# A change to a kernel

A Trainium2 kernel in raw Bass. Each change is traced through the code before it is run; then its result is given, and at the end why.

## The inputs

From the reference program:

~~~python
D_MODEL = 1024
BATCH = 1
SEQ = 1024
DEPTH = 1
MIX_WIDTH = D_MODEL
CONV_WIDTH = MIX_WIDTH // 2
CONV_GROUPS = 8
CONV_K = 3
RET_WIDTH = MIX_WIDTH - CONV_WIDTH
RET_HEADS = 4
RET_HEAD_DIM = RET_WIDTH // RET_HEADS
RET_CHUNK = 128
ROPE_BASE = 10000.0
D_FF = 4 * D_MODEL
NORM_EPS = 1e-6
IN_COLS = 3 * CONV_WIDTH + 4 * RET_WIDTH
DEPTH_2 = 2
N_MIXERS = 2
CONV_K_2 = 4
EPS = 1e-6
M_INNER = 2 * D_MODEL
M_HEADS = 4
M_DV = M_INNER // M_HEADS
M_DK = M_DV // 2
M_CHUNK = 64
R_WIDTH = 3 * D_MODEL // 2
R_BLOCKS = 8
R_BS = R_WIDTH // R_BLOCKS
LRU_C = 8.0
N_A = (DEPTH_2 + 1) // 2
N_B = DEPTH_2 // 2
_drawn_inputs = setup_inputs
def setup_inputs(seed=0):
    out = dict(first_inputs(seed))
    for name, value in second_inputs(seed + 1).items():
        if name != "x":
            out[name + "_2"] = value
    return out
def setup_inputs(seed=0):
    import zlib
    import numpy as np
    out = dict(_drawn_inputs(seed))
    spreads = {}
    factors = {'m_b_i_2': 64.0,
     'm_skip_2': 3.599,
     'r_b_a_2': 39.77,
     'r_b_x_2': 23.819,
     'm_norm_w_2': 3.074}
    for name, (base, spread) in spreads.items():
        noise = np.random.default_rng([zlib.crc32(name.encode()), seed]).standard_normal(out[name].shape)
        drawn = base * np.exp(spread * noise) if base else spread * noise
        out[name] = __import__('jax').numpy.asarray(drawn.astype(out[name].dtype))
    for name, factor in factors.items():
        out[name] = (out[name] * factor).astype(out[name].dtype)
    return out
~~~

## The kernel

This version passes the check below. Parts that the changes do not touch are left out, as marked.

~~~python
from contextlib import ExitStack
import concourse.bass as bass
from concourse import mybir
F32 = mybir.dt.float32
F32R = mybir.dt.float32r
ACT = mybir.ActivationFunctionType
ALU = mybir.AluOpType
ds = bass.ds
P = 128
D = 1024
S = 1024
KT = D // P
HALF = 512
# ... lines 14 to 16 left out
CHUNK = 128
CONSTS = 9 * 16
NCH = S // CHUNK
RET_COL = 1536
FF_BLOCKS = 8
M_HEADS = 4
M_INNER = 2048
MT = M_INNER // P
DV = 512
DK = 256
VT = DV // P
KK = DK // P
ROWS = M_HEADS * NCH
R_WIDTH = 1536
R_TILES = R_WIDTH // P
R_PAIRS = 4
# ... lines 33 to 54 left out
    at, out = 0, {}
# ... lines 56 to 59 left out
UNIT0, UNITS = first_of(2)
# ... lines 61 to 65 left out
def slot_uses(first, per, i, k):
    return first // 2 + (per // 2) * i + k // 2
VEC = [("n1g", KT), ("n2g", KT), ("n3g", KT), ("n4g", KT), ("n5g", KT), ("n6g", KT),
       ("cnw", 3 * CONV_TILES), ("cng", CONV_TILES), ("rng", RET_HEADS), ("zeta", RET_HEADS),
       ("chunk_decay", RET_HEADS), ("mcw", 4 * MT), ("mcb", MT), ("mnw", MT), ("msk", MT),
       ("rcw", 4 * R_TILES), ("rcb", R_TILES), ("rba", R_TILES), ("rbx", R_TILES),
       ("lam", R_TILES)]
VEC_AT = {}
VEC_N = 0
for _name, _n in VEC:
# ... lines 76 to 85 stand in the diff
def from1(n):
    return n + 1
def from16(n):
    return n + 16
def build(nc, d):
    ctx = ExitStack()
    with ctx:
        def dram(name, shape):
            return nc.dram_tensor(name, shape, F32, kind="Internal").ap()
        by_name = {}
# ... lines 96 to 106 left out
        o_kept = dram("o_kept", (MT, P, S))
        zn_kept = dram("zn_kept", (MT, P, S))
        zs_kept = dram("zs_kept", (MT, P, S))
# ... lines 110 to 130 left out
        raw = keep("w_raw", [P, 2, 1024])
        wh = keep("w_hi", [P, 2, 1024], F32R)
        wl = keep("w_lo", [P, 2, 1024], F32R)
        ident = keep("ident", [P, P])
        identr = keep("identr", [P, P], F32R)
        ones = keep("ones", [P, P])
        eps = keep("eps", [P, 1])
        zero = keep("zero", [P, 1])
        onesr = keep("onesr", [P, 4], F32R)
# ... lines 140 to 187 left out
        GXh = put("m_x_hi", [P, VT, S], F32R)
        GXl = put("m_x_lo", [P, VT, S], F32R)
        Vh = put("m_v_hi", [P, NCH, DV], F32R)
        Vl = put("m_v_lo", [P, NCH, DV], F32R)
        Mqh = put("m_q_hi", [P, KK, S], F32R)
        Mql = put("m_q_lo", [P, KK, S], F32R)
        Mkh = put("m_k_hi", [P, KK, S], F32R)
        Mkl = put("m_k_lo", [P, KK, S], F32R)
        Cf = put("m_c", [P, KK, 514])
        Ch = put("m_c_hi", [P, KK, 514], F32R)
        Cl = put("m_c_lo", [P, KK, 514], F32R)
        negmask = put("negmask", [P, P])
        cols = put("cols", [P, 5, ROWS])
        hc = put("head_cols", [P, 6, NCH])
        dlb = put("dlb", [P, ROWS])
        num = put("m_num", [P, DV])
        dcol = put("m_dcol", [P, 8])
        bst = put("m_bst", [P, 8])
        mst = put("m_mst", [P, 4])
        c_at = [U_AT - 2 * 4 * S, U_AT - 4 * S]
        Msh = place("m_s_hi", [P, S], F32R, at=c_at[0])[0]
        Msl = place("m_s_lo", [P, S], F32R, at=c_at[1])[0]
        ab_at = U_AT - 4 * 4 * S
        t1 = place("m_t1", [P, DV], F32, at=ab_at)[0]
        hh = place("m_hh", [P, DV], F32, at=ab_at + 2048)[0]
        yy = place("m_y", [P, DV], F32, at=ab_at + 4096)[0]
        och = put("m_och", [P, VT, CHUNK])
        znc = put("m_znc", [P, VT, CHUNK])
        zsc = put("m_zsc", [P, VT, CHUNK])
# ... lines 217 to 225 left out
        gone = put("gone", [ROWS, P])
# ... lines 227 to 237 left out
        PJ = ctx.enter_context(nc.psum_tensor("proj", [P, 2, 1024], F32))
        AX = ctx.enter_context(nc.psum_tensor("aux", [P, 2, 1024], F32))
        consts = sem("consts")
        consts_r = sem("consts_r")
        w_loaded = [sem("w_loaded0"), sem("w_loaded1")]
        w_rounded = sem("w_rounded")
        w_split = [sem("w_split0"), sem("w_split1")]
        w_used = [sem("w_used0"), sem("w_used1")]
# ... lines 246 to 260 left out
        g_ready = sem("g_ready")
        x_scaled = sem("x_scaled")
        def use(phase, i, k):
            return slot_uses(UNIT0[phase], UNITS_OF[phase], i, k)
# ... lines 265 to 268 left out
        NORMS = ["norm1", "norm2", "norm3", "norm4", "norm5", "norm6"]
        GAINS = dict(norm1="n1g", norm2="n2g", norm3="n3g", norm4="n4g", norm5="n5g", norm6="n6g")
        SOURCE = dict(norm1=("read", 0, 0), norm2=("conv_down", 0, 0), norm3=("ffn", FF_BLOCKS - 1, 4),
                      norm5=("mlstm", M_HEADS - 1, 8), norm6=("lru", R_PAIRS - 1, 12))
# ... lines 273 to 290 left out
        c = sems("c_pad c_0 c_1 c_2 c_y c_sq c_rstd c_n")
        f_sq = sem("f_sq")
        m = sems("m_pad m_c0 m_c1 m_c2 m_conv m_xc m_zn m_zs st_xm st_xc st_zn st_zs st_o "
# ... lines 294 to 302 left out
        def _(sp):
            for t in range(8):
                if t >= 2:
                    sp.wait_ge(pj_full[t % 2], t // 2)
                sp.dma_start((B, C)[t % 2][:, :], d["x"][t * P:(t + 1) * P, :]) \
                    .then_inc(xt_loaded[t % 2], 16)
            def load(phase, i, k, src, width):
                n = use(phase, i, k)
                sp.wait_ge(w_split[k % 2], from1(n))
                dst = raw[:, k % 2, :].rearrange("p (t n) -> p t n", n=width)[:, 0:src.shape[1], 0:src.shape[2]]
                sp.dma_start(dst, src).then_inc(w_loaded[k % 2], 16)
# ... lines 314 to 319 left out
            sp.wait_ge(x_spilled, 16)
            sp.wait_ge(g_ready, GREADY["ret"] + RET_HEADS)
            sp.dma_start(X[:, :, :], x_kept).then_inc(x_back, 16)
# ... lines 323 to 334 left out
            with sp.Fori(0, MT // 2) as i:
                for jj in range(2):
                    for k in range(3):
                        load("inner", i, jj * 3 + k, m_in[:, :, ds(i * 256 + (k * M_INNER + jj * P), P)], P)
            with sp.Fori(0, M_HEADS) as i:
                for k in range(2):
                    load("mlstm", i, k, m_v[:, ds(i * VT + 2 * k, 2), :], DV)
                for kept, q in ((xm_kept, 0), (xc_kept, 1)):
                    for t in range(VT):
                        u = 4 * q + t
                        if u >= 2:
                            sp.wait_ge(h["h_xsplit"], 8 * i + u - 1)
                        elif u == 0:
                            for s in ("st_xm", "st_xc", "st_zn", "st_zs", "st_o"):
                                sp.wait_ge(m[s], from16(16 * MT))
                            sp.wait_ge(h["h_done"], from1(NCH * i))
                        sp.dma_start((A, B)[t % 2][:, :], kept[ds(i * VT + t, 1), :, :].rearrange("a p s -> (a p) s")) \
                            .then_inc(h["h_x%d" % (t % 2)], 16)
                load("mlstm", i, 2, m_q[:, ds(i * VT, VT), :], DK)
# ... lines 354 to 365 stand in the diff
                for k in range(3):
                    load("lru", i, k, r_in[:, :, ds(i * 384 + k * P, P)], P)
                for k, w in ((3, d["gate_a"]), (4, d["gate_x"])):
                    load("lru", i, k, w[ds(i, 1), :, :].rearrange("a p (t n) -> (a p) t n", n=P), P)
                for k in range(3):
                    load("lru", i, 5 + k, r_in[:, :, ds(i * 384 + (R_WIDTH + k * P), P)], P)
                load_down("lru", i, 8, r_out, i * RT, RT)
            for t in range(8):
                sp.wait_ge(pj_free[t % 2], tile("write", 0, t) + 1)
                sp.dma_start(d["out"][t * P:(t + 1) * P, :], (B, C)[t % 2][:, :]).then_inc(out_stored[t % 2], 16)
            for s in out_stored:
                sp.wait_ge(s, 64)
        @block.gpsimd
# ... lines 379 to 393 stand in the diff
            mm = nc.tensor.matmul
            def mm3(out, lh, ll, rh, rl, start, stop, closes=None):
                first = mm(out, lh, rh, start=start, stop=False)
                if closes is not None:
                    first.then_inc(w_used[closes], 1)
                mm(out, lh, rl, start=False, stop=False)
                return mm(out, ll, rh, start=False, stop=stop)
            def start_unit(phase, i, k):
                pe.wait_ge(w_split[k % 2], from1(use(phase, i, k) + 1))
            def start_tile(phase, i, k):
# ... lines 404 to 406 left out
            def project(phase, i, k, p, xh, xl, kts, width, col, waits=None, closes=True):
                s = k % 2
                start_tile(phase, i, p)
                for kt in range(kts):
                    if waits is not None:
                        pe.wait_ge(*waits(kt))
                    at = kt * width + col
                    for j in range(2):
                        tok = slice(j * HALF, (j + 1) * HALF)
                        ins = mm3(PJ[:, p % 2, tok], wh[:, s, at:at + P], wl[:, s, at:at + P],
                                  xh[:, kt, tok], xl[:, kt, tok], kt == 0, kt == kts - 1,
                                  1 - s if closes and kt == 0 and j == 0 else None)
                ins.then_inc(pj_full[p % 2], 1)
# ... lines 420 to 432 stand in the diff
                    start_aux(phase, 0, j)
                for t in range(KT):
                    pe.wait_ge(sq_ready, first + t + 1)
                    for j in range(2):
                        ins = mm(AX[:, j, 0:HALF], ones[:, :], (A, B)[t % 2][:, j * HALF:(j + 1) * HALF],
                                 start=t == 0, stop=t == KT - 1)
                        if t == KT - 1:
                            ins.then_inc(ax_full[j], 1)
                        elif j == 1:
                            ins.then_inc(sq_used, 1)
            u_wait = lambda phase: (lambda kt: (u_ready, UREADY[phase] + kt + 1))
            pe.wait_ge(consts, CONSTS)
            pe.wait_ge(consts_r, 4)
            for t in range(8):
                pe.wait_ge(xt_loaded[t % 2], 16 * (t // 2 + 1))
                start_tile("read", 0, t)
                for kt in range(KT):
                    ins = nc.tensor.transpose(PJ[:, t % 2, kt * P:(kt + 1) * P],
                                              (B, C)[t % 2][:, kt * P:(kt + 1) * P], ident[:, :])
# ... lines 452 to 530 left out
            mm(AX[:, 1, 0:ROWS], ones[0:ROWS, :], gdiag[:, :], start=True, stop=True).then_inc(ax_full[1], 1)
            with pe.Fori(0, M_HEADS) as i:
# ... lines 533 to 535 left out
                    start_tile("mlstm", i, p)
# ... lines 537 to 546 left out
                start_aux("mlstm", i, 0)
                pe.wait_ge(h["h_diag"], i + 1)
                for j in range(2):
                    tok = slice(j * HALF, (j + 1) * HALF)
                    mm(AX[:, 0, tok], ones[:, :], Dt[:, tok], start=True, stop=False).then_inc(w_used[j], 1)
                for j in range(2):
                    ins = mm(AX[:, 0, j * HALF:(j + 1) * HALF], ident[:, :],
                             negmask[:, :].unsqueeze(1).broadcast_to([P, 4, P]), start=False, stop=True)
                ins.then_inc(ax_full[0], 1)
                pe.wait_ge(h["h_xsplit"], 8 * i + 8)
                for k in range(2):
                    start_unit("mlstm", i, 2 + k)
                    for j in range(2):
                        project("mlstm", i, 2 + k, 4 + 2 * k + j, GXh, GXl, VT, DK, j * P,
                                closes=k == 1 and j == 0)
                start_aux("mlstm", i, 1)
                for kk in range(KK):
                    pe.wait_ge(pj_free[kk], tile("mlstm", i, 6 + kk) + 1)
                for n in range(NCH):
# ... lines 566 to 572 stand in the diff
                    for n in range(NCH):
                        at = slice(n * P, (n + 1) * P)
                        mm(AX[:, kk, at], Mkh[:, kk, at], identr[:, :], start=True, stop=False)
                        ins = mm(AX[:, kk, at], Mkl[:, kk, at], identr[:, :], start=False, stop=True)
                    ins.then_inc(ax_full[kk], 1)
                for s in range(2):
                    pe.wait_ge(pj_free[s], tile("mlstm", i, 6 + s) + 1)
# ... lines 580 to 625 stand in the diff
                    up("lru", i, k, k, u_wait("norm5") if k == 0 else None)
                pe.wait_ge(l["l_xclo"], from1(3 * i + 3))
                for k in range(2):
                    s = (3 + k) % 2
                    start_unit("lru", i, 3 + k)
                    for t in range(RT):
                        qs = [q for q, (_, b) in enumerate(GATE_TILES) if b == t]
                        p = 3 + 3 * k + t
                        start_tile("lru", i, p)
                        for q in qs:
                            for j in range(2):
                                tok = slice(j * HALF, (j + 1) * HALF)
                                ins = mm3(PJ[:, p % 2, tok], wh[:, s, q * P:(q + 1) * P],
                                          wl[:, s, q * P:(q + 1) * P], XCh[:, GATE_TILES[q][0], tok],
# ... lines 640 to 644 left out
                down("lru", i, 8, 12, G3h, G3l, RT, GREADY["lru"] + 3 * i)
# ... lines 646 to 654 left out
        def _(act):
            raise_starts(act, "act")
            def fn(out, in_, func, scale=1.0, bias=0.0):
                return nc.scalar.activation(out, in_, func, bias=bias, scale=scale)
            def norm(phase):
                first = 8 * NORMS.index(phase)
# ... lines 661 to 673 left out
                for j in range(2):
                    at = slice(j * HALF, (j + 1) * HALF)
                    act.wait_ge(ax_full[j], aux(phase, 0, j) + 1)
                    fn(C[:, at], AX[:, j, 0:HALF], ACT.Ln, 1.0 / D, eps[:, 0:1]).then_inc(ax_free[j], 1)
                    act.wait_ge(ax_free[j], aux(phase, 0, j) + 1)
                    fn(Dt[:, at], C[:, at], ACT.Exp, -0.5).then_inc(rstd_ready, 1)
                if phase in UREADY:
                    for t in range(KT):
                        act.wait_ge(y_ready, UREADY[phase] + t + 1)
                        fn(Uh[:, t, :], (A, B)[t % 2][:, :], ACT.Copy).then_inc(u_rounded, 1)
            for dst, name in ((ident, "ident"), (ones, "ones"), (group64, "group64"), (vec, "vec"),
                              (mbif, "mbif"), (cos, "cos"), (sin, "sin"), (decay, "decay"), (xi, "xi")):
                act.dma_start(dst[tuple(slice(None) for _ in dst.shape)], d[name]).then_inc(consts, 16)
# ... lines 687 to 774 left out
            with act.Fori(0, MT // 2) as i:
                for jj in range(2):
# ... lines 777 to 795 left out
                    act.wait_ge(m["m_zn"], from1(2 * i + jj))
                    fn(H[:, :], PJ[:, s, :], ACT.Silu).then_inc(pj_free[s], 1)
# ... lines 798 to 800 left out
                    fn(O[:, :], PJ[:, s, :], ACT.Sigmoid).then_inc(pj_free[s], 1)
# ... lines 802 to 804 left out
                    act.wait_ge(m["m_zs"], from1(2 * i + (jj + 1)))
                    act.dma_start(zs_kept[ds(j, 1), :, :].rearrange("a p s -> (a p) s"), Q[:, :]) \
                        .then_inc(m["st_zs"], 16)
                    act.wait_ge(m["m_zn"], from1(2 * i + (jj + 1)))
# ... lines 809 to 811 left out
            for s in range(2):
                act.wait_ge(pj_full[s], tile("mlstm", 0, 0))
            act.dma_start(gi[:, :], gate_kept[0].rearrange("h (c t) -> (h c) t", t=CHUNK)).then_inc(m["g_back"], 16)
            act.dma_start(gf[:, :], gate_kept[1].rearrange("h (c t) -> (h c) t", t=CHUNK)).then_inc(m["g_back"], 16)
# ... lines 816 to 832 left out
            act.dma_start(last_kept[2].rearrange("(h c) -> h c", c=NCH), sc4[:, 2, 0:NCH]).then_inc(m["ga_mback"], 16)
# ... lines 834 to 840 left out
            fn(cols[:, :, :].rearrange("p q r -> p (q r)"), AX[:, 0, 0:5 * ROWS], ACT.Copy).then_inc(ax_free[0], 1)
            act.wait_ge(ax_full[1], aux("gate", 0, 1) + 1)
            fn(dlb[:, :], AX[:, 1, 0:ROWS], ACT.Copy).then_inc(ax_free[1], 1)
            with act.Fori(0, M_HEADS) as i:
                def stage(u):
                    act.wait_ge(h["h_x%d" % (u % 2)], 64 * i + 16 * (u // 2 + 1))
                    fn(GXh[:, u % 4, :], (A, B)[u % 2][:, :], ACT.Copy).then_inc(h["h_xround"], 1)
                act.wait_ge(pj_full[1], tile("mlstm", i, 0))
                for u in range(4):
                    stage(u)
                for p in range(4):
                    act.wait_ge(pj_full[p % 2], tile("mlstm", i, p) + 1)
                    fn(Vh[:, 2 * p:2 * p + 2, :].rearrange("p a s -> p (a s)"), PJ[:, p % 2, :], ACT.Copy) \
# ... lines 854 to 856 left out
                for kk in range(KK):
                    act.wait_ge(pj_full[kk], tile("mlstm", i, 4 + kk) + 1)
                    fn(Mqh[:, kk, :], PJ[:, kk, :], ACT.Copy, DK ** -0.5).then_inc(h["h_qhi"], 1)
                for kk in range(KK):
                    act.wait_ge(pj_full[kk], tile("mlstm", i, 6 + kk) + 1)
                    fn(Mkh[:, kk, :], PJ[:, kk, :], ACT.Copy).then_inc(h["h_khi"], 1)
                act.wait_ge(ax_free[0], aux("mlstm", i, 0) + 1)
                fn(Dt[:, :], Dt[:, :], ACT.Exp).then_inc(h["h_w"], 1)
                act.wait_ge(ax_free[1], aux("mlstm", i, 1) + 1)
                fn(Msh[:, :], B[:, :], ACT.Copy).then_inc(h["h_smhi"], 1)
# ... lines 867 to 887 stand in the diff
                    s = t % 2
                    act.wait_ge(pj_full[s], tile("lru", i, t) + 1)
                    act.wait_ge(l["l_xc"], from1(3 * i + t))
                    if t == 0:
                        act.wait_ge(g_ready, 3 * i + GREADY["lru"])
                    fn(A[:, :], PJ[:, s, :], ACT.Copy).then_inc(pj_free[s], 1)
                    act.wait_ge(l["l_xc"], from1(3 * i + (t + 1)))
                    fn(XCh[:, t, :], B[:, :], ACT.Copy).then_inc(l["l_xchi"], 1)
                for t in range(RT):
                    s = (3 + t) % 2
                    act.wait_ge(pj_full[s], tile("lru", i, 3 + t) + 1)
                    fn(R3[:, t, :], PJ[:, s, :], ACT.Sigmoid, 1.0, v("rba", 3 * i + t)).then_inc(pj_free[s], 1)
                for t in range(RT):
# ... lines 901 to 903 left out
                    fn(B[:, :], PJ[:, s, :], ACT.Sigmoid, 1.0, v("rbx", 3 * i + t)).then_inc(pj_free[s], 1)
# ... lines 905 to 908 left out
                    fn(Dt[:, :], R3[:, t, :], ACT.Sqrt, -1.0).then_inc(l["l_sqrt"], 1)
                act.wait_ge(pj_full[1], tile("lru", i, 0))
                for t in range(RT):
# ... lines 912 to 914 left out
                    act.wait_ge(g_ready, 3 * i + (GREADY["lru"] + t))
                    fn(A[:, :], PJ[:, s, :], ACT.Silu).then_inc(pj_free[s], 1)
                    act.wait_ge(l["l_y"], 3 * i + (t + 1))
                    fn(G3h[:, t, :], A[:, :], ACT.Copy).then_inc(g_rounded, 1)
            norm("norm6")
        @block.vector
        def _(dve):
            raise_starts(dve, "dve")
            V = nc.vector
            def tt(out, a, b, op=ALU.mult):
                return V.tensor_tensor(out, a, b, op)
            def stt(out, a, s, b, op0=ALU.mult, op1=ALU.add):
                return V.scalar_tensor_tensor(out=out, in0=a, scalar=s, in1=b, op0=op0, op1=op1)
            def lo(out, whole, hi):
                return V.tensor_tensor(out, whole, hi.bitcast(F32), ALU.subtract)
            def norm(phase):
                dve.wait_ge(rstd_ready, 2 * NORMS.index(phase) + 2)
                g = GAINS[phase]
                if phase not in UREADY:
                    for t in range(KT):
                        stt(X[:, t, :], X[:, t, :], v(g, t), Dt[:, :], ALU.mult, ALU.mult).then_inc(x_scaled, 1)
                    return
                for t in range(KT + 1):
# ... lines 938 to 942 left out
                    if t >= 1:
                        dve.wait_ge(u_rounded, UREADY[phase] + t)
                        lo(Ul[:, t - 1, :], (A, B)[(t - 1) % 2][:, :], Uh[:, t - 1, :]).then_inc(u_ready, 1)
            def add_down(phase, i, p0):
                for t in range(KT):
                    s = (p0 + t) % 2
                    dve.wait_ge(pj_full[s], tile(phase, i, p0 + t) + 1)
                    tt(X[:, t, :], PJ[:, s, :], X[:, t, :], ALU.add).then_inc(pj_free[s], 1)
            V.memset(eps[:, :], EPS).then_inc(consts_r, 1)
            V.memset(zero[:, :], 0.0).then_inc(consts_r, 1)
            dve.wait_ge(consts, CONSTS)
            V.tensor_copy(identr[:, :], ident[:, :]).then_inc(consts_r, 1)
            V.tensor_copy(onesr[:, :], ones[:, 0:4]).then_inc(consts_r, 1)
# ... lines 956 to 1077 left out
            def step(ins):
# ... lines 1079 to 1104 left out
            V.tensor_copy(gcol[:, 0:1], gF[:, CHUNK - 1:CHUNK]).then_inc(m["ga_last"], 1)
            V.tensor_copy(gcol[:, 1:2], gA[:, CHUNK - 1:CHUNK]).then_inc(m["ga_last"], 1)
            dve.wait_ge(m["ga_lastback"], 48)
            V.memset(sc4[:, 2, 0:1], 0.0).then_inc(m["ga_m"], 1)
            V.tensor_tensor_scan(sc4[:, 2, 1:NCH + 1], sc4[:, 1, 0:NCH], sc4[:, 0, 0:NCH], 0.0,
                                 ALU.max, ALU.add).then_inc(m["ga_m"], 1)
# ... lines 1111 to 1113 left out
            V.tensor_scalar(gcol[:, 3:4], gM[:, CHUNK - 1:CHUNK], -1.0, None, ALU.mult).then_inc(m["ga_rows"], 1)
            V.tensor_scalar(g5[:, 1, :], gM[:, :], -1.0, None, ALU.mult).then_inc(m["ga_rows"], 1)
# ... lines 1116 to 1120 left out
            with dve.Fori(0, M_HEADS) as i:
                V.tensor_copy(hc[:, 0:5, :], cols[:, :, ds(NCH * i, NCH)])
                V.tensor_copy(hc[:, 5, :], dlb[:, ds(NCH * i, NCH)]).then_inc(h["h_hc"], 1)
                dve.wait_ge(h["h_hc"], i + 1)
                tt(by_chunk(Dt), ident[:, :].unsqueeze(1).broadcast_to([P, NCH, P]),
                   hc[:, 1, :].unsqueeze(2).broadcast_to([P, NCH, P])).then_inc(h["h_diag"], 1)
                def stage(u):
                    dve.wait_ge(h["h_xround"], 8 * i + (u + 1))
                    lo(GXl[:, u % 4, :], (A, B)[u % 2][:, :], GXh[:, u % 4, :]).then_inc(h["h_xsplit"], 1)
                for u in range(4):
                    stage(u)
                for p in range(4):
                    dve.wait_ge(h["h_vhi"], 4 * i + (p + 1))
                    lo(Vl[:, 2 * p:2 * p + 2, :].rearrange("p a s -> p (a s)"), PJ[:, p % 2, :],
                       Vh[:, 2 * p:2 * p + 2, :].rearrange("p a s -> p (a s)")).then_inc(pj_free[p % 2], 1)
                dve.wait_ge(ax_full[0], aux("mlstm", i, 0) + 1)
                tt(by_chunk(Dt), by_chunk(AX[:, 0, :]), hc[:, 0, :].unsqueeze(2).broadcast_to([P, NCH, P]),
                   ALU.add).then_inc(ax_free[0], 1)
                for u in range(4, 8):
                    stage(u)
                for kk in range(KK):
                    dve.wait_ge(h["h_qhi"], 2 * i + (kk + 1))
                    stt(Mql[:, kk, :], PJ[:, kk, :], DK ** -0.5, Mqh[:, kk, :].bitcast(F32), ALU.mult,
                        ALU.subtract).then_inc(pj_free[kk], 1)
                for kk in range(KK):
                    dve.wait_ge(h["h_khi"], 2 * i + (kk + 1))
                    lo(Mkl[:, kk, :], PJ[:, kk, :], Mkh[:, kk, :]).then_inc(pj_free[kk], 1)
                dve.wait_ge(h["h_w"], i + 1)
                dve.wait_ge(ax_full[1], aux("mlstm", i, 1) + 1)
                tt(B[:, :], AX[:, 1, :], Dt[:, :]).then_inc(ax_free[1], 1)
                dve.wait_ge(h["h_smhi"], i + 1)
                lo(Msl[:, :], B[:, :], Msh[:, :]).then_inc(h["h_smlo"], 1)
                dve.wait_ge(h["h_smlo"], i + 1)
                for kk in range(KK):
                    dve.wait_ge(ax_full[kk], aux("mlstm", i, 2 + kk) + 1)
                    tt(by_chunk((A, B)[kk]), by_chunk(AX[:, kk, :]),
                       hc[:, 4, :].unsqueeze(2).broadcast_to([P, NCH, P])).then_inc(ax_free[kk], 1)
                for kk in range(KK):
# ... lines 1159 to 1216 stand in the diff
            dve.wait_ge(l["l_pad"], 1)
            with dve.Fori(0, R_PAIRS) as i:
                for t in range(RT):
                    j = 3 * i + t
                    dve.wait_ge(pj_free[t % 2], tile("lru", i, t) + 1)
                    dve.wait_ge(l["l_xclo"], from1(3 * i + t))
                    V.tensor_scalar(B[:, :], Ap[:, 5:5 + S], v("rcw", j), v("rcb", j), ALU.mult, ALU.add) \
                        .then_inc(l["l_c0"], 1)
                    dve.wait_ge(l["l_c0"], 3 * i + (t + 1))
                    stt(B[:, :], Ap[:, 6:6 + S], v("rcw", R_TILES + j), B[:, :]).then_inc(l["l_c1"], 1)
                    dve.wait_ge(l["l_c1"], 3 * i + (t + 1))
                    stt(B[:, :], Ap[:, 7:7 + S], v("rcw", 2 * R_TILES + j), B[:, :]).then_inc(l["l_c2"], 1)
                    dve.wait_ge(l["l_c2"], 3 * i + (t + 1))
                    stt(B[:, :], Ap[:, 8:8 + S], v("rcw", 3 * R_TILES + j), B[:, :]).then_inc(l["l_xc"], 1)
                    dve.wait_ge(l["l_xchi"], 3 * i + (t + 1))
                    lo(XCl[:, t, :], B[:, :], XCh[:, t, :]).then_inc(l["l_xclo"], 1)
# ... lines 1233 to 1237 left out
                for t in range(RT):
                    dve.wait_ge(l["l_ix"], from1(3 * i + t))
                    tt(A[:, :], XCh[:, t, :].bitcast(F32), XCl[:, t, :].bitcast(F32), ALU.add).then_inc(l["l_x"], 1)
                    dve.wait_ge(l["l_x"], 3 * i + (t + 1))
                    dve.wait_ge(pj_free[(6 + t) % 2], tile("lru", i, 6 + t) + 1)
                    tt(B[:, :], B[:, :], A[:, :]).then_inc(l["l_ix"], 1)
                    dve.wait_ge(l["l_th"], 3 * i + (t + 1))
                    tt(R3[:, t, :], C[:, :], C[:, :]).then_inc(l["l_aa"], 1)
                    dve.wait_ge(l["l_aa"], 3 * i + (t + 1))
                    stt(R3[:, t, :], R3[:, t, :], 1.0, Dt[:, :], ALU.add, ALU.mult).then_inc(l["l_e"], 1)
                    dve.wait_ge(l["l_sqrt"], 3 * i + (t + 1))
                    dve.wait_ge(l["l_ix"], from1(3 * i + (t + 1)))
                    tt(B[:, :], B[:, :], Dt[:, :]).then_inc(l["l_bt"], 1)
# ... lines 1251 to 1253 left out
                for t in range(RT):
                    dve.wait_ge(pj_free[(9 + t) % 2], tile("lru", i, 9 + t) + 1)
                    dve.wait_ge(l["l_h"], from1(3 * i + (t + 1)))
                    tt(A[:, :], A[:, :], R3[:, t, :]).then_inc(l["l_y"], 1)
                    dve.wait_ge(g_rounded, 3 * i + (GREADY["lru"] + t + 1))
                    lo(G3l[:, t, :], A[:, :], G3h[:, t, :]).then_inc(g_ready, 1)
                add_down("lru", i, 12)
            norm("norm6")
            for t in range(8):
# ... lines 1263 to 1266 left out
                V.tensor_copy(T[:, :], PJ[:, t % 2, :]).then_inc(pj_free[t % 2], 1)
def kernel(**inputs):
# ... lines 1269 to 1334 left out
    got = run_bass_kernel_spmd(nc, [feeds], core_ids=[0])
    return np.asarray(got.results[0]["out"]).reshape(1, S, D)
~~~

## The check

Each version is built for the chip and then run in the instruction-level simulator with its race detector on. The run must end, and the outputs must be finite and agree with the reference within bounds. A version can fail by a data race, a semaphore race, a deadlock, NaN or inf, wrong values, a read of memory that it has not written, or a refusal by the build. The simulator fills memory that was never written with NaN and refuses most reads of bytes that still belong to an earlier tile. The race detector takes semaphore waits and drains, with what follows from them, as order. Queue order serves between TensorE's matmuls and transposes, except in the row-tile case below; on another engine it does not order a compute instruction's write after an earlier compute instruction's read, whatever the distance. It also counts as data races, when nothing orders them, two engines on one PSUM bank and 32-partition quadrant, reads included; two matmuls from different row tiles of one tiling mode into one bank and quadrant; and two Pool instructions in which different Q7 cores both read or both write the same 16 partitions, the cores being counted from each operand's start partition. A wait on an engine's compute instruction covers its earlier compute instructions. Most reads of SBUF or PSUM bytes last written under another tensor's name are refused, padding included.

## Change 1, to the kernel above

~~~diff
--- before.py
+++ after.py
@@ -76,10 +76,10 @@
     VEC_AT[_name] = VEC_N
     VEC_N += _n
 START1 = {
-    "pool": ["w_split0", "w_split1"],
-    "pe": ["w_used0", "h_qc", "h_hnT"],
+    "pool": ["w_split0", "w_split1", "h_y", "h_done"],
+    "pe": ["w_used0", "h_qc", "h_oT", "h_hnT"],
     "act": ["g_rounded", "h_t1", "h_yhi", "m_xc"],
-    "dve": ["g_ready", "c_y", "c_n", "m_conv", "m_zs", "m_zn", "h_done", "h_hh", "h_y1", "h_y", "h_den",
+    "dve": ["g_ready", "c_y", "c_n", "m_conv", "m_zs", "m_zn", "h_hh", "h_y1", "h_den",
             "h_num", "l_xc", "l_h", "l_ix", "l_xclo"],
 }
 START16 = {"act": ["st_xm", "st_xc", "st_zn", "st_zs", "st_o"]}
@@ -354,12 +354,16 @@
                 load("mlstm", i, 3, m_k[:, ds(i * VT, VT), :], DK)
                 for k in range(2):
                     load("mlstm", i, 4 + k, m_out[:, ds(i * VT, VT), k * 256:(k + 1) * 256], 256)
-                for n in range(NCH):
-                    for kept, dst, got, gone in ((o_kept, och, "h_och", "h_hh"), (zn_kept, znc, "h_znc", "h_y1"),
-                                                 (zs_kept, zsc, "h_zsc", "h_y")):
-                        sp.wait_ge(h[gone], from1(NCH * i + n))
-                        sp.dma_start(dst[:, :, :], kept[ds(i * VT, VT), :, n * CHUNK:(n + 1) * CHUNK]
-                                     .rearrange("t p s -> p t s")).then_inc(h[got], 16)
+                def stage_chunk(kept, dst, got, gone, n):
+                    sp.wait_ge(h[gone], from1(NCH * i + n))
+                    sp.dma_start(dst[:, :, :], kept[ds(i * VT, VT), :, n * CHUNK:(n + 1) * CHUNK]
+                                 .rearrange("t p s -> p t s")).then_inc(h[got], 16)
+                for n in range(NCH + 1):
+                    if n < NCH:
+                        stage_chunk(o_kept, och, "h_och", "h_oT", n)
+                    if n >= 1:
+                        stage_chunk(zn_kept, znc, "h_znc", "h_y1", n - 1)
+                        stage_chunk(zs_kept, zsc, "h_zsc", "h_y", n - 1)
                 for k in range(2, 4):
                     load("mlstm", i, 4 + k, m_out[:, ds(i * VT, VT), k * 256:(k + 1) * 256], 256)
             with sp.Fori(0, R_PAIRS) as i:
@@ -379,15 +383,36 @@
         def _(pool):
             raise_starts(pool, "pool")
             pool.wait_ge(consts_r, 4)
-            with pool.Fori(0, UNITS // 2) as i:
+            def split_unit(s, n):
+                pool.wait_ge(w_loaded[s], 16 * n + 16)
+                pool.wait_ge(w_used[s], n + 1)
+                nc.gpsimd.tensor_tensor(wh[:, s, :], raw[:, s, :], zero[:, 0:1].broadcast_to([P, 1024]),
+                                        ALU.add).then_inc(w_rounded, 1)
+                pool.wait_ge(w_rounded, 2 * n + (s + 1))
+                nc.gpsimd.tensor_tensor(wl[:, s, :], raw[:, s, :], wh[:, s, :].bitcast(F32),
+                                        ALU.subtract).then_inc(w_split[s], 1)
+            with pool.Fori(0, UNIT0["mlstm"] // 2) as i:
                 for s in range(2):
-                    pool.wait_ge(w_loaded[s], 16 * i + 16)
-                    pool.wait_ge(w_used[s], i + 1)
-                    nc.gpsimd.tensor_tensor(wh[:, s, :], raw[:, s, :], zero[:, 0:1].broadcast_to([P, 1024]),
-                                            ALU.add).then_inc(w_rounded, 1)
-                    pool.wait_ge(w_rounded, 2 * i + (s + 1))
-                    nc.gpsimd.tensor_tensor(wl[:, s, :], raw[:, s, :], wh[:, s, :].bitcast(F32),
-                                            ALU.subtract).then_inc(w_split[s], 1)
+                    split_unit(s, i)
+            with pool.Fori(0, M_HEADS) as i:
+                for k in range(6):
+                    split_unit(k % 2, use("mlstm", i, k))
+                for n in range(NCH):
+                    g = NCH * i + n
+                    pool.wait_ge(h["h_y1"], from1(g + 1))
+                    pool.wait_ge(h["h_zsc"], 16 * g + 16)
+                    nc.gpsimd.tensor_tensor(yy[:, :], yy[:, :], zsc[:, :, :].rearrange("p t s -> p (t s)"),
+                                            ALU.add).then_inc(h["h_y"], 1)
+                    pool.wait_ge(h["h_yhi"], from1(g + 1))
+                    nc.gpsimd.tensor_tensor(GXl[:, :, n * P:(n + 1) * P],
+                                            yy[:, :].rearrange("p (t s) -> p t s", t=VT),
+                                            GXh[:, :, n * P:(n + 1) * P].bitcast(F32),
+                                            ALU.subtract).then_inc(h["h_done"], 1)
+                for k in range(6, 8):
+                    split_unit(k % 2, use("mlstm", i, k))
+            with pool.Fori(0, (UNITS - UNIT0["norm5"]) // 2) as i:
+                for s in range(2):
+                    split_unit(s, i + UNIT0["norm5"] // 2)
         @block.tensor
         def _(pe):
             raise_starts(pe, "pe")
@@ -420,13 +445,14 @@
             def up(phase, i, k, p, waits=None):
                 start_unit(phase, i, k)
                 project(phase, i, k, p, Uh, Ul, KT, P, 0, waits)
-            def down(phase, i, k0, p0, gh, gl, kts, ready=None):
+            def down(phase, i, k0, p0, gh, gl, kts, ready=None, closes_first=True):
                 for k in range(4):
                     start_unit(phase, i, k0 + k)
                     for j in range(2):
                         first = k == 0 and j == 0 and ready is not None
                         project(phase, i, k0 + k, p0 + 2 * k + j, gh, gl, kts, 256, j * P,
-                                (lambda kt: (g_ready, ready + kt + 1)) if first else None, j == 0)
+                                (lambda kt: (g_ready, ready + kt + 1)) if first else None,
+                                j == 0 and (k > 0 or closes_first))
             def norm_sums(phase):
                 first = 8 * NORMS.index(phase)
                 for j in range(2):
@@ -566,7 +592,7 @@
                     at = slice(n * P, (n + 1) * P)
                     for kk in range(KK):
                         ins = mm3(AX[:, 1, at], Mkh[:, kk, at], Mkl[:, kk, at], Mqh[:, kk, at], Mql[:, kk, at],
-                                  kk == 0, kk == KK - 1)
+                                  kk == 0, kk == KK - 1, 1 if n == 0 and kk == 0 else None)
                 ins.then_inc(ax_full[1], 1)
                 for kk in range(KK):
                     start_aux("mlstm", i, 2 + kk)
@@ -580,46 +606,51 @@
                     pe.wait_ge(ax_free[s], aux("mlstm", i, 2 + s) + 1)
                 pe.wait_ge(h["h_smlo"], i + 1)
                 pe.wait_ge(h["h_ktlo"], 2 * i + 2)
-                for n in range(NCH):
-                    g = NCH * i + n
-                    at = slice(n * P, (n + 1) * P)
-                    pe.wait_ge(h["h_clo"], g + 1)
-                    pe.wait_ge(h["h_t1"], from1(g))
-                    pe.wait_ge(h["h_den"], from1(g))
-                    for kk in range(KK):
-                        mm3(PJ[:, 0, 0:DV], Mqh[:, kk, at], Mql[:, kk, at], Ch[:, kk, 0:DV], Cl[:, kk, 0:DV],
-                            kk == 0, kk == KK - 1)
-                    for kk in range(KK):
-                        mm3(AX[:, 1, 0:2], Mqh[:, kk, at], Mql[:, kk, at], Ch[:, kk, DV:DV + 2],
-                            Cl[:, kk, DV:DV + 2], kk == 0, kk == KK - 1)
-                    mm(AX[:, 1, 2:4], Msh[:, at], onesr[:, 0:2], start=True, stop=False)
-                    mm(AX[:, 1, 2:4], Msl[:, at], onesr[:, 0:2], start=False, stop=True).then_inc(h["h_qc"], 1)
-                    pe.wait_ge(h["h_num"], from1(g))
-                    mm3(PJ[:, 0, DV:2 * DV], Msh[:, at], Msl[:, at], Vh[:, n, :], Vl[:, n, :], True, True) \
-                        .then_inc(h["h_sv"], 1)
-                    if n < NCH - 1:
-                        pe.wait_ge(h["h_c"], g + 1)
+                for step in range(NCH + 1):
+                    if step < NCH:
+                        n = step
+                        g = NCH * i + n
+                        at = slice(n * P, (n + 1) * P)
+                        if n < NCH - 1:
+                            pe.wait_ge(h["h_c"], g + 1)
+                            for kk in range(KK):
+                                mm3(AX[:, 0, kk * DV:(kk + 1) * DV], Mkh[:, kk, at], Mkl[:, kk, at],
+                                    Vh[:, n, :], Vl[:, n, :], True, True)
+                            for kk in range(KK):
+                                add = AX[:, 1, HALF + 2 * kk:HALF + 2 * kk + 2]
+                                mm(add, Mkh[:, kk, at], onesr[:, 0:2], start=True, stop=False)
+                                ins = mm(add, Mkl[:, kk, at], onesr[:, 0:2], start=False, stop=True)
+                            ins.then_inc(h["h_cu"], 1)
+                        pe.wait_ge(h["h_och"], 16 * (g + 1))
+                        pe.wait_ge(h["h_hh"], from1(g))
+                        for t in range(VT):
+                            ins = nc.tensor.transpose(PJ[:, 1, t * P:(t + 1) * P], och[:, t, :], ident[:, :])
+                        ins.then_inc(h["h_oT"], 1)
+                        pe.wait_ge(h["h_num"], from1(g))
+                        mm3(PJ[:, 0, DV:2 * DV], Msh[:, at], Msl[:, at], Vh[:, n, :], Vl[:, n, :], True, True) \
+                            .then_inc(h["h_sv"], 1)
+                        pe.wait_ge(h["h_clo"], g + 1)
+                        pe.wait_ge(h["h_t1"], from1(g))
+                        pe.wait_ge(h["h_den"], from1(g))
                         for kk in range(KK):
-                            mm3(AX[:, 0, kk * DV:(kk + 1) * DV], Mkh[:, kk, at], Mkl[:, kk, at],
-                                Vh[:, n, :], Vl[:, n, :], True, True)
+                            mm3(PJ[:, 0, 0:DV], Mqh[:, kk, at], Mql[:, kk, at], Ch[:, kk, 0:DV],
+                                Cl[:, kk, 0:DV], kk == 0, kk == KK - 1)
                         for kk in range(KK):
-                            add = AX[:, 1, HALF + 2 * kk:HALF + 2 * kk + 2]
-                            mm(add, Mkh[:, kk, at], onesr[:, 0:2], start=True, stop=False)
-                            ins = mm(add, Mkl[:, kk, at], onesr[:, 0:2], start=False, stop=True)
-                        ins.then_inc(h["h_cu"], 1)
-                    pe.wait_ge(h["h_och"], 16 * (g + 1))
-                    pe.wait_ge(h["h_hh"], from1(g))
-                    for t in range(VT):
-                        ins = nc.tensor.transpose(PJ[:, 1, t * P:(t + 1) * P], och[:, t, :], ident[:, :])
-                    ins.then_inc(h["h_oT"], 1)
-                    pe.wait_ge(h["h_hn"], g + 1)
-                    pe.wait_ge(h["h_y1"], from1(g))
-                    for t in range(VT):
-                        ins = nc.tensor.transpose(PJ[:, 1, HALF + t * P:HALF + (t + 1) * P],
-                                                  hh[:, t * P:(t + 1) * P], ident[:, :])
-                    ins.then_inc(h["h_hnT"], 1)
+                            mm3(AX[:, 1, 0:2], Mqh[:, kk, at], Mql[:, kk, at], Ch[:, kk, DV:DV + 2],
+                                Cl[:, kk, DV:DV + 2], kk == 0, kk == KK - 1)
+                        mm(AX[:, 1, 2:4], Msh[:, at], onesr[:, 0:2], start=True, stop=False)
+                        mm(AX[:, 1, 2:4], Msl[:, at], onesr[:, 0:2], start=False, stop=True) \
+                            .then_inc(h["h_qc"], 1)
+                    if step >= 1:
+                        g = NCH * i + (step - 1)
+                        pe.wait_ge(h["h_hn"], g + 1)
+                        pe.wait_ge(h["h_y1"], from1(g))
+                        for t in range(VT):
+                            ins = nc.tensor.transpose(PJ[:, 1, HALF + t * P:HALF + (t + 1) * P],
+                                                      hh[:, t * P:(t + 1) * P], ident[:, :])
+                        ins.then_inc(h["h_hnT"], 1)
                 pe.wait_ge(h["h_done"], from1(NCH * i + NCH))
-                down("mlstm", i, 4, 8, GXh, GXl, VT)
+                down("mlstm", i, 4, 8, GXh, GXl, VT, closes_first=False)
             norm_sums("norm5")
             with pe.Fori(0, R_PAIRS) as i:
                 for k in range(3):
@@ -867,21 +898,26 @@
                 for kk in range(KK):
                     act.wait_ge(ax_free[kk], aux("mlstm", i, 2 + kk) + 1)
                     fn(Mkh[:, kk, :], (A, B)[kk][:, :], ACT.Copy).then_inc(h["h_kthi"], 1)
-                for n in range(NCH):
-                    g = NCH * i + n
-                    act.wait_ge(h["h_c"], g + 1)
-                    act.wait_ge(h["h_qc"], from1(g))
-                    fn(Ch[:, :, :], Cf[:, :, :], ACT.Copy).then_inc(h["h_chi"], 1)
-                    act.wait_ge(h["h_qc"], from1(g + 1))
-                    act.wait_ge(h["h_num"], from1(g))
-                    if n == 0:
-                        act.wait_ge(h["h_ktlo"], 2 * i + 2)
-                    fn(t1[:, :], PJ[:, 0, 0:DV], ACT.Copy, hc[:, 2, n:n + 1]).then_inc(h["h_t1"], 1)
-                    act.wait_ge(h["h_st2"], g + 1)
-                    fn(mst[:, 2:3], mst[:, 1:2], ACT.Sqrt, 1.0, eps[:, 0:1]).then_inc(h["h_std"], 1)
-                    act.wait_ge(h["h_y"], from1(g + 1))
-                    fn(GXh[:, :, n * P:(n + 1) * P], yy[:, :].rearrange("p (t s) -> p t s", t=VT), ACT.Copy) \
-                        .then_inc(h["h_yhi"], 1)
+                for step in range(NCH + 2):
+                    if step < NCH:
+                        g = NCH * i + step
+                        act.wait_ge(h["h_c"], g + 1)
+                        act.wait_ge(h["h_qc"], from1(g))
+                        fn(Ch[:, :, :], Cf[:, :, :], ACT.Copy).then_inc(h["h_chi"], 1)
+                    if 1 <= step <= NCH:
+                        act.wait_ge(h["h_st2"], NCH * i + step)
+                        fn(mst[:, 2:3], mst[:, 1:2], ACT.Sqrt, 1.0, eps[:, 0:1]).then_inc(h["h_std"], 1)
+                    if step < NCH:
+                        act.wait_ge(h["h_qc"], from1(g + 1))
+                        act.wait_ge(h["h_num"], from1(g))
+                        if step == 0:
+                            act.wait_ge(h["h_ktlo"], 2 * i + 2)
+                        fn(t1[:, :], PJ[:, 0, 0:DV], ACT.Copy, hc[:, 2, step:step + 1]).then_inc(h["h_t1"], 1)
+                    if step >= 2:
+                        n = step - 2
+                        act.wait_ge(h["h_y"], from1(NCH * i + (n + 1)))
+                        fn(GXh[:, :, n * P:(n + 1) * P], yy[:, :].rearrange("p (t s) -> p t s", t=VT),
+                           ACT.Copy).then_inc(h["h_yhi"], 1)
             norm("norm5")
             with act.Fori(0, R_PAIRS) as i:
                 for t in range(RT):
@@ -1159,58 +1195,60 @@
                     dve.wait_ge(h["h_kthi"], 2 * i + (kk + 1))
                     lo(Mkl[:, kk, :], (A, B)[kk][:, :], Mkh[:, kk, :]).then_inc(h["h_ktlo"], 1)
                 V.memset(Cf[:, :, :], 0.0).then_inc(h["h_c"], 1)
-                for n in range(NCH):
-                    g = NCH * i + n
-                    dve.wait_ge(h["h_chi"], g + 1)
-                    dve.wait_ge(h["h_c"], g + 1)
-                    lo(Cl[:, :, :], Cf[:, :, :], Ch[:, :, :]).then_inc(h["h_clo"], 1)
-                    dve.wait_ge(h["h_qc"], from1(g + 1))
-                    V.tensor_scalar(dcol[:, 0:1], AX[:, 1, 0:1], hc[:, 2, n:n + 1], AX[:, 1, 2:3], ALU.mult,
-                                    ALU.add).then_inc(h["h_den"], 1)
-                    dve.wait_ge(h["h_den"], from1(g + 1))
-                    V.tensor_scalar(dcol[:, 3:4], dcol[:, 0:1], -1.0, hc[:, 3, n:n + 1], ALU.mult,
-                                    ALU.max).then_inc(h["h_d0"], 1)
-                    dve.wait_ge(h["h_d0"], g + 1)
-                    tt(dcol[:, 1:2], dcol[:, 0:1], dcol[:, 3:4], ALU.max).then_inc(h["h_d1"], 1)
-                    dve.wait_ge(h["h_d1"], g + 1)
-                    V.reciprocal(dcol[:, 2:3], dcol[:, 1:2]).then_inc(h["h_d2"], 1)
-                    dve.wait_ge(h["h_t1"], from1(g + 1))
-                    dve.wait_ge(h["h_sv"], g + 1)
-                    tt(num[:, :], PJ[:, 0, DV:2 * DV], t1[:, :], ALU.add).then_inc(h["h_num"], 1)
-                    if n < NCH - 1:
-                        dve.wait_ge(h["h_cu"], 7 * i + (n + 1))
-                        for kk in range(KK):
-                            stt(Cf[:, kk, 0:DV], Cf[:, kk, 0:DV], hc[:, 5, n:n + 1],
-                                AX[:, 0, kk * DV:(kk + 1) * DV])
+                for step in range(NCH + 2):
+                    if 1 <= step < NCH:
+                        n = step - 1
+                        dve.wait_ge(h["h_cu"], 7 * i + step)
+                        dve.wait_ge(h["h_clo"], NCH * i + step)
+                        stt(Cf[:, :, 0:DV], Cf[:, :, 0:DV], hc[:, 5, n:n + 1],
+                            AX[:, 0, :].rearrange("p (k a) -> p k a", k=KK))
                         stt(Cf[:, :, DV:DV + 2], Cf[:, :, DV:DV + 2], hc[:, 5, n:n + 1],
                             AX[:, 1, HALF:HALF + 4].rearrange("p (k a) -> p k a", k=KK)).then_inc(h["h_c"], 1)
-                    dve.wait_ge(h["h_oT"], g + 1)
-                    dve.wait_ge(h["h_num"], from1(g + 1))
-                    dve.wait_ge(h["h_d2"], g + 1)
-                    dve.wait_ge(h["h_hnT"], from1(g))
-                    stt(hh[:, :], num[:, :], dcol[:, 2:3], PJ[:, 1, 0:DV], ALU.mult, ALU.mult).then_inc(h["h_hh"], 1)
-                    dve.wait_ge(h["h_hh"], from1(g + 1))
-                    V.bn_stats(bst[:, 0:6], hh[:, :]).then_inc(h["h_st"], 1)
-                    dve.wait_ge(h["h_st"], g + 1)
-                    V.memset(dcol[:, 7:8], 0.0)
-                    V.bn_aggr(mst[:, 0:2], bst[:, 0:6]).then_inc(h["h_st2"], 1)
-                    dve.wait_ge(h["h_std"], g + 1)
-                    V.reciprocal(mst[:, 3:4], mst[:, 2:3]).then_inc(h["h_rs"], 1)
-                    dve.wait_ge(h["h_rs"], g + 1)
-                    V.tensor_scalar(hh[:, :], hh[:, :], mst[:, 0:1], mst[:, 3:4], ALU.subtract, ALU.mult) \
-                        .then_inc(h["h_hn"], 1)
-                    dve.wait_ge(h["h_hnT"], from1(g + 1))
-                    dve.wait_ge(h["h_znc"], 16 * g + 16)
-                    dve.wait_ge(h["h_yhi"], from1(g))
-                    tt(yy[:, :], PJ[:, 1, DV:2 * DV], znc[:, :, :].rearrange("p t s -> p (t s)")) \
-                        .then_inc(h["h_y1"], 1)
-                    dve.wait_ge(h["h_y1"], from1(g + 1))
-                    dve.wait_ge(h["h_zsc"], 16 * g + 16)
-                    tt(yy[:, :], yy[:, :], zsc[:, :, :].rearrange("p t s -> p (t s)"), ALU.add) \
-                        .then_inc(h["h_y"], 1)
-                    dve.wait_ge(h["h_yhi"], from1(g + 1))
-                    lo(GXl[:, :, n * P:(n + 1) * P], yy[:, :].rearrange("p (t s) -> p t s", t=VT),
-                       GXh[:, :, n * P:(n + 1) * P]).then_inc(h["h_done"], 1)
+                    if 1 <= step <= NCH:
+                        n = step - 1
+                        g = NCH * i + n
+                        dve.wait_ge(h["h_qc"], from1(g + 1))
+                        V.tensor_scalar(dcol[:, 0:1], AX[:, 1, 0:1], hc[:, 2, n:n + 1], AX[:, 1, 2:3], ALU.mult,
+                                        ALU.add).then_inc(h["h_den"], 1)
+                        dve.wait_ge(h["h_den"], from1(g + 1))
+                        V.tensor_scalar(dcol[:, 3:4], dcol[:, 0:1], -1.0, hc[:, 3, n:n + 1], ALU.mult,
+                                        ALU.max).then_inc(h["h_d0"], 1)
+                        dve.wait_ge(h["h_t1"], from1(g + 1))
+                        dve.wait_ge(h["h_sv"], g + 1)
+                        tt(num[:, :], PJ[:, 0, DV:2 * DV], t1[:, :], ALU.add).then_inc(h["h_num"], 1)
+                        dve.wait_ge(h["h_d0"], g + 1)
+                        tt(dcol[:, 1:2], dcol[:, 0:1], dcol[:, 3:4], ALU.max).then_inc(h["h_d1"], 1)
+                        dve.wait_ge(h["h_d1"], g + 1)
+                        V.reciprocal(dcol[:, 2:3], dcol[:, 1:2]).then_inc(h["h_d2"], 1)
+                        dve.wait_ge(h["h_oT"], from1(g + 1))
+                        dve.wait_ge(h["h_num"], from1(g + 1))
+                        dve.wait_ge(h["h_d2"], g + 1)
+                        dve.wait_ge(h["h_hnT"], from1(g))
+                        stt(hh[:, :], num[:, :], dcol[:, 2:3], PJ[:, 1, 0:DV], ALU.mult, ALU.mult) \
+                            .then_inc(h["h_hh"], 1)
+                        dve.wait_ge(h["h_hh"], from1(g + 1))
+                        V.bn_stats(bst[:, 0:6], hh[:, :]).then_inc(h["h_st"], 1)
+                        dve.wait_ge(h["h_st"], g + 1)
+                        V.memset(dcol[:, 7:8], 0.0)
+                        V.bn_aggr(mst[:, 0:2], bst[:, 0:6]).then_inc(h["h_st2"], 1)
+                    if step < NCH:
+                        g = NCH * i + step
+                        dve.wait_ge(h["h_chi"], g + 1)
+                        lo(Cl[:, :, :], Cf[:, :, :], Ch[:, :, :]).then_inc(h["h_clo"], 1)
+                    if step >= 2:
+                        g = NCH * i + (step - 2)
+                        dve.wait_ge(h["h_hnT"], from1(g + 1))
+                        dve.wait_ge(h["h_znc"], 16 * g + 16)
+                        dve.wait_ge(h["h_done"], from1(g))
+                        tt(yy[:, :], PJ[:, 1, DV:2 * DV], znc[:, :, :].rearrange("p t s -> p (t s)")) \
+                            .then_inc(h["h_y1"], 1)
+                    if 1 <= step <= NCH:
+                        g = NCH * i + (step - 1)
+                        dve.wait_ge(h["h_std"], g + 1)
+                        V.reciprocal(mst[:, 3:4], mst[:, 2:3]).then_inc(h["h_rs"], 1)
+                        dve.wait_ge(h["h_rs"], g + 1)
+                        V.tensor_scalar(hh[:, :], hh[:, :], mst[:, 0:1], mst[:, 3:4], ALU.subtract, ALU.mult) \
+                            .then_inc(h["h_hn"], 1)
                 add_down("mlstm", i, 8)
             norm("norm5")
             V.memset(Ap[:, 0:8], 0.0).then_inc(l["l_pad"], 1)
~~~

### Trace

1. Hunks in order.
   - START1: `h_y` and `h_done` move from dve to pool, and `h_oT` gains a start of 1 on pe.
   - SP: `och` is staged one chunk ahead of `znc`/`zsc`, gated by `h_oT` instead of `h_hh`.
   - Pool: one unit loop becomes three, with the `zsc` add and the `GXl` subtraction now on Pool.
   - `down`: `closes_first`.
   - Scores: the first `mm3` increments `w_used[1]`.
   - PE chunk loop: reordered, with hn transposes a step late (PJ, AX banks).
   - ACT: std and yhi skewed.
   - DVE: skewed, and the two `Cf` updates are merged into one.

2. Starts. `h_oT` begins at 1. DVE waits `h_oT, from1(g + 1)`, which is 2 for g=0, met after the first oT transposes. SP waits `from1(NCH*i + n)`, which is 1 for chunk 0 and 2 for chunk 1. `h_y` and `h_done` are both raised and incremented by Pool only. These counts agree, and each semaphore has one incrementing engine.

3. `w_used`. Does moving an increment break the weight slots? For each head, the printed lines gave `w_used[0]`: the ones matmul, unit 3, unit 5, unit 7. They gave `w_used[1]`: the ones matmul, unit 4, unit 6, plus whatever lines 537-546 hold, untouched. Now unit 4's increment is dropped by `j == 0 and (k > 0 or closes_first)`, and the scores give one at n=0, kk=0. The total is unchanged. The scores follow unit 3's projection on PE, and the Trainium skill's TensorE page states that matmuls start and complete in program order, so slot 1 is free by then. Unit 5 can be split before the chunks.

4. Pool loops. `split_unit(k % 2, use("mlstm", i, k))` gives n = base + 4i + k//2, in order, so `2 * n + (s + 1)` counts every unit once. Loop one ends at `UNIT0["mlstm"] // 2` and loop three starts at `UNIT0["norm5"] // 2`. The table's body is left out. `NORMS` and `aux(phase, ...)` use norm names as phases, and 32 mlstm units lie between. SP loads units 4 and 5 before its chunk loop and 6 and 7 after it, the same cut Pool uses, so neither blocks the other.

5. Pool operands. `yy`, `zsc`, `GXh` and `GXl` are SBUF. Shapes are [P,512], then [P,4,128] on all three operands. All start at partition 0, so each core keeps its own partitions. F32R output with a bitcast input matches the `wl` form. No PSUM is touched.

6. `yy` and `GXl` order.
   - DVE writes `yy` after `h_done, from1(g)`, i.e. after Pool's subtraction of the previous chunk, itself after `h_yhi`. So ACT's read is covered too.
   - Pool adds after `h_y1` and `h_zsc`; ACT reads after `h_y`; Pool subtracts after `h_yhi`.
   - Earlier PE reads of `GXl` in the q/k projections precede hnT, which precedes y1.
   - SP reuses `zsc` after `h_y`, and reuses A/B after `h_done` 8i+1.

7. Do `t1`, `hh` and `yy`, which lie over the A/B area, collide at a head's start? ACT's `t1` at step 0 waits `h_ktlo, 2*i + 2`. DVE's first `hh` waits `h_t1`, then `h_num`. Both are therefore after the last A/B reads, and each name is written before it is read.

8. Deadlock, middle trip s=3.
   - PE: Cu(3) needs DVE's Cf update at step 3, which needs Cu(2). oT(3) needs och(3) and hh(2). sv(3) needs num(2). qC(3) needs clo(3), t1(2) and den(2). Last, hnT(2) needs hn(2) and y1(1).
   - DVE: update, chunk 2 through st2 (needs qc(2), t1(2), sv(2), oT(2), hnT(1)), clo(3) (needs chi(3)), y1(1) (needs hnT(1), znc(1), done(0)), then hn(2) (needs std(2)).
   - ACT: chi(3), std(2), t1(3), yhi(1). It reaches step 3 after yhi(0), which needs y(0), from y1(0) in DVE step 2; done(0) follows from that yhi.
   - SP: znc(2) waits y1(1), zsc(2) waits y(1), and only then och(4). None needs PE step 4.
   No cycle appears.

9. First and last trips. At step 0 PE passes `h_hh`, `h_num`, `h_t1` and `h_den` on their starts, and `h_clo` 1 comes from memset, chi, lo. `h_c` gains 1 + 7 per head and `h_cu` 7, matching `NCH*i` and `7 * i + step`. At step 8 DVE closes chunk 7, PE transposes hn(7) and ACT does std(7). At step 9 DVE does y1(7) and ACT yhi(7). SP's n=8 stages only znc(7) and zsc(7). PE then waits `h_done` 8i+9.

10. PSUM banks. PJ0a is qC (ACT reads), PJ0b sv, PJ1a oT, PJ1b hnT, AX0 the two Cu halves, AX1a the denominators, AX1b the four n columns. Each rewrite has its wait: `h_t1`, `h_num`, `h_hh`, `h_y1`, `h_c`, `h_den`. Could Cu(s) in AX1b meet den(s-1) in AX1a? They are columns 512 and up against 0 to 3, so different banks. Both AX1b groups close before the next opens, and the skill's PSUM page says `first_mm` clears bits, not data, so columns 512-513 survive.

11. DVE same-engine hazards.
   - The merged `Cf` update waits `h_clo, NCH*i + step`, covering the previous lo's read, and ACT's through `h_chi`. Its operands are [P,2,512] with one PSUM tensor.
   - The dropped `h_c` wait before lo follows from `h_chi`.
   - `Cl` is rewritten after `h_qc` of the previous chunk.
   - `mst[0:2]` is rewritten after hn(s-2): `h_hn`, PE, then `h_hnT, from1(g)`.
   - `dcol` columns are guarded by `h_d0`, `h_d1`, `h_d2` and `h_hh`; `num` by `h_hh`; `bst` by `h_std`.

12. Head boundary. `hc` is rewritten after `h_t1` and `h_d0` of chunk 7. The `Cf` memset comes after `h_qc` of chunk 7, which PE issues after `h_clo`. `Dt` over the score tiles comes after `h_qc` and `h_sv`. Rebinding `step` in the vector function happens after the gate code that defines it; printed later lines do not call it.

13. No fault found on printed lines. The riskiest new access is DVE's write of `yy` while Pool and ACT still read the earlier chunk, closed by `dve.wait_ge(h["h_done"], from1(g))`. The remaining doubt lies in the left-out phase table. The forecast is a pass.

Verdict before the run: it passes the check (chance of passing: 84 in 100).

### Result

The version passed the check.

## Why change 1 passed

A near version deadlocked:

~~~text
DeadlockException: Deadlock detected!
simulate(): machine quiescent with 8 timeline(s) still parked — deadlock:
  Core 0: SP waits for PL, PL waits for PE, PE waits for SP.
  The program has branches, so an instruction said to be still to come may never run.
  Core 0: SP is stuck at I-501 (DMACopy, kernel.py:359): h_y (Sem226) is 1 and must be >= 2. PL I-798 (TensorTensor, kernel.py:404) would add 1, but comes 5 instructions after I-783, where PL is stuck; 7 more instructions would add to it.
[cut]
~~~

From that version to this one:

~~~diff
--- before.py
+++ after.py
@@ -446,5 +446,5 @@
                 start_unit(phase, i, k)
                 project(phase, i, k, p, Uh, Ul, KT, P, 0, waits)
-            def down(phase, i, k0, p0, gh, gl, kts, ready=None):
+            def down(phase, i, k0, p0, gh, gl, kts, ready=None, closes_first=True):
                 for k in range(4):
                     start_unit(phase, i, k0 + k)
@@ -452,5 +452,6 @@
                         first = k == 0 and j == 0 and ready is not None
                         project(phase, i, k0 + k, p0 + 2 * k + j, gh, gl, kts, 256, j * P,
-                                (lambda kt: (g_ready, ready + kt + 1)) if first else None, j == 0)
+                                (lambda kt: (g_ready, ready + kt + 1)) if first else None,
+                                j == 0 and (k > 0 or closes_first))
             def norm_sums(phase):
                 first = 8 * NORMS.index(phase)
@@ -592,5 +593,5 @@
                     for kk in range(KK):
                         ins = mm3(AX[:, 1, at], Mkh[:, kk, at], Mkl[:, kk, at], Mqh[:, kk, at], Mql[:, kk, at],
-                                  kk == 0, kk == KK - 1)
+                                  kk == 0, kk == KK - 1, 1 if n == 0 and kk == 0 else None)
                 ins.then_inc(ax_full[1], 1)
                 for kk in range(KK):
@@ -650,5 +651,5 @@
                         ins.then_inc(h["h_hnT"], 1)
                 pe.wait_ge(h["h_done"], from1(NCH * i + NCH))
-                down("mlstm", i, 4, 8, GXh, GXl, VT)
+                down("mlstm", i, 4, 8, GXh, GXl, VT, closes_first=False)
             norm_sums("norm5")
             with pe.Fori(0, R_PAIRS) as i:
~~~

The easiest place to break is the weight handover. The code's rule: `split_unit` waits on `w_used[s]`, and Pool now issues `split_unit` for mlstm units 4 and 5 before the chunks in which it produces `h_y` and `h_done`. Unit 5 uses slot 1, last read by unit 3's projection.

In the near version slot 1's release was the first matmul of unit 4 in `down`, after `pe.wait_ge(h["h_done"], from1(NCH * i + NCH))`. So Pool needed a PE increment that PE gives only after Pool's own chunk work.

The message fits: SP waits for `h_y` 2, chunk 1's `zsc` reload in head 0, and Pool is stuck ahead of that add. Its wait is not printed, but the message says that PL waits for PE, and of Pool's waits before that add only those on `w_used` are raised by PE; unit 3's projection has already given unit 4's slot 0, so it is unit 5's `w_used[1]`. PE is then likely held at `h_och` for chunk 3, which SP would load next.

The passing version moves the increment to the scores, `1 if n == 0 and kk == 0 else None`, and suppresses it in `down` with `closes_first=False`. Each head's count is unchanged. The release is sound because the scores follow unit 3's projection on PE, and the Trainium skill's TensorE page says matmuls start and complete in program order. Units 6 and 7 are split after the chunks, when `down` can release their slots.

On a chip. No chip run of this version is shown, and a pass in the simulator leaves that open.

The trace in hindsight. The forecast was right. Step 3 decided it: it found the moved `w_used[1]` increment, kept the total, and concluded that unit 5 can be split before the chunks. Step 4 matched Pool's split order with SP's loads, and step 8 found no cycle in the chunk loop. Step 3 leaned on lines 537-546 for the rest of slot 1's increments, and step 4 on the left-out phase table for the loop bounds; steps 7 and 12 took the overlaps from a layout that is not fully printed. The pass settles the phase-table doubt named in step 13, since all three Pool loops ran with matching counts.

To carry over. When work that a queue's consumers need is placed behind a resource wait on the same queue, check that the release is issued before the point where the releasing engine waits for that work. Moving a release earlier must keep its count and still follow the resource's last read.
